# A change to a kernel

A Trainium2 kernel in raw Bass for eight cores. Each change is traced through the code before it is run; then its result is given, and at the end why.

## The inputs

From the reference program:

~~~python
D_MODEL = 1024
BATCH = 1
SEQ = 1024
DEPTH = 1
GRID_W = 64
CTX_LEN = 256
N_MLA_HEADS = 8
MLA_Q_RANK = 256
MLA_KV_RANK = 128
MLA_NOPE_DIM = 64
MLA_ROPE_DIM = 32
MLA_QK_DIM = MLA_NOPE_DIM + MLA_ROPE_DIM
MLA_V_DIM = 64
N_GLA_HEADS = 4
GLA_DK = 64
GLA_DV = 128
GLA_GATE_RANK = 16
GLA_GATE_NORM = 16.0
GLA_CHUNK = 64
D_FF = 2816
MACARON_WEIGHT = 0.5
Q_BLOCK = 128
ROPE_BASE = 10000.0
EPS = 1e-6
N_MOD = 9
D_MLA_OUT = N_MLA_HEADS * MLA_V_DIM
D_GLA_OUT = N_GLA_HEADS * GLA_DV
D_MIX = D_MLA_OUT + D_GLA_OUT
IN_SPLITS = (MLA_Q_RANK, MLA_KV_RANK + MLA_ROPE_DIM, N_GLA_HEADS * GLA_DK, N_GLA_HEADS * GLA_DK,
             D_GLA_OUT, D_GLA_OUT, 2 * GLA_GATE_RANK)
D_IN = 256 + 160 + 256 + 256 + 512 + 512 + 32
kernel_name = "hybrid_mla_gla_macaron_dit_block"
_drawn_inputs = setup_inputs
def setup_inputs(seed: int = 0) -> dict:
    key = jax.random.key(seed)
    ks = jax.random.split(key, 24)
    f32 = jnp.float32
    nrm = lambda k, shape, s: jax.random.normal(k, shape, f32) * s
    L, D = DEPTH, D_MODEL
    return {
        "x": nrm(ks[0], (BATCH, SEQ, D), 1.0),
        "c": nrm(ks[1], (BATCH, D), 1.0),
        "ctx": nrm(ks[2], (BATCH, CTX_LEN, D), 1.0),
        "c_ctx": nrm(ks[3], (D,), 1.0),
        "w_ada": nrm(ks[4], (L, D, N_MOD * D), 0.5 * D ** -0.5),
        "b_ada": nrm(ks[5], (L, N_MOD * D), 0.02),
        "norm_pre": 1.0 + nrm(ks[6], (L, 3, D), 0.05),
        "norm_post": 1.0 + nrm(ks[7], (L, 3, D), 0.05),
        "ffn1_w_in": nrm(ks[8], (L, D, 2 * D_FF), D ** -0.5),
        "ffn1_w_out": nrm(ks[9], (L, D_FF, D), D_FF ** -0.5),
        "ffn2_w_in": nrm(ks[10], (L, D, 2 * D_FF), D ** -0.5),
        "ffn2_w_out": nrm(ks[11], (L, D_FF, D), D_FF ** -0.5),
        "w_in": nrm(ks[12], (L, D, D_IN), D ** -0.5),
        "mla_q_norm": 1.0 + nrm(ks[13], (L, MLA_Q_RANK), 0.05),
        "mla_w_qb": nrm(ks[14], (L, MLA_Q_RANK, N_MLA_HEADS * MLA_QK_DIM), MLA_Q_RANK ** -0.5),
        "mla_kv_norm": 1.0 + nrm(ks[15], (L, MLA_KV_RANK), 0.05),
        "mla_w_kvb": nrm(ks[16], (L, MLA_KV_RANK, N_MLA_HEADS * (MLA_NOPE_DIM + MLA_V_DIM)), MLA_KV_RANK ** -0.5),
        "gla_w_a_fwd": nrm(ks[17], (L, GLA_GATE_RANK, N_GLA_HEADS * GLA_DK), GLA_GATE_RANK ** -0.5),
        "gla_b_a_fwd": nrm(ks[18], (L, N_GLA_HEADS * GLA_DK), 0.1),
        "gla_w_a_bwd": nrm(ks[19], (L, GLA_GATE_RANK, N_GLA_HEADS * GLA_DK), GLA_GATE_RANK ** -0.5),
        "gla_b_a_bwd": nrm(ks[20], (L, N_GLA_HEADS * GLA_DK), 0.1),
        "gla_norm": 1.0 + nrm(ks[21], (L, GLA_DV), 0.05),
        "w_out": nrm(ks[22], (L, D_MIX, D), D_MIX ** -0.5),
    }
def setup_inputs(seed=0):
    import zlib
    import numpy as np
    out = dict(_drawn_inputs(seed))
    spreads = {}
    factors = {'norm_post': 2.913,
     'mla_q_norm': 8.0,
     'mla_kv_norm': 8.0,
     'gla_b_a_fwd': 6.474,
     'gla_b_a_bwd': 6.363,
     'gla_norm': 20.797}
    for name, (base, spread) in spreads.items():
        noise = np.random.default_rng([zlib.crc32(name.encode()), seed]).standard_normal(out[name].shape)
        drawn = base * np.exp(spread * noise) if base else spread * noise
        out[name] = __import__('jax').numpy.asarray(drawn.astype(out[name].dtype))
    for name, factor in factors.items():
        out[name] = (out[name] * factor).astype(out[name].dtype)
    return out
~~~

## The kernel

This version passes the check below. Parts that the changes do not touch are left out, as marked.

~~~python
from contextlib import ExitStack
import numpy as np
import concourse.bass as bass
from concourse import mybir
CORES = 8
P = 128
D = 1024
DK = D // P
LAT = 1024
CTX = 256
TOK = LAT + CTX
FF = 2816
FJ = FF // P
# ... lines 14 to 42 left out
def build(nc, x_t, cond, cond_cols, w_shift, w_ada, b_ada, pre, post, f1_in, f1_out, f2_in, f2_out, w_ks, w_tm, w_ow,
          rope_wa, consts_d, mask_d, gnorm_d, w_qb, w_kvb, w_out, out):
    with ExitStack() as ctx:
# ... lines 46 to 50 left out
        def put(name, shape, dt, at=None):
            size = int(np.prod(shape[1:])) * (1 if dt == U8 else 4)
            at = plan["at"] if at is None else at
# ... lines 54 to 57 left out
        bank = ctx.enter_context(nc.psum_tensor("bank", [P, 8, BANK], F32))
# ... lines 59 to 85 left out
        b_hi = [put(f"b_hi{i}", [P, 4, BANK], F32R, at=kb(hi)) for i, (hi, _) in enumerate(B_AT)]
        b_lo = [put(f"b_lo{i}", [P, 4, BANK], F32R, at=kb(lo)) for i, (_, lo) in enumerate(B_AT)]
        bc_hi = put("bc_hi", [P, DK, CTX], F32R, at=kb(180))
        bc_lo = put("bc_lo", [P, DK, CTX], F32R, at=kb(188))
        b12_hi = put("b12_hi", [P, 4, BANK], F32R, at=kb(64))
        b12_lo = put("b12_lo", [P, 4, BANK], F32R, at=kb(104))
        x_11, x_12, x_21, x_22 = (put(f"x_{n}", [P, 4, BANK], F32, at=kb(at))
                                  for n, at in (("11", 112), ("12", 156), ("21", 164), ("22", 172)))
        x_ctx = put("x_ctx", [P, DK, CTX], F32, at=kb(132))
        t_12 = put("t_12", [P, 4, BANK], F32, at=kb(132))
        n1_sq = put("n1_sq", [P, 4, BANK], F32, at=kb(80))
        n1_r = put("n1_r", [P, 2, BANK], F32, at=kb(148))
        n1_rc = put("n1_rc", [P, CTX], F32, at=kb(198))
        w1_raw = put("w1_raw", [P, 2, 2, DK, P], F32, at=kb(72))
        comb = put("comb", [P, 4, 4, P], F32, at=kb(88))
        RING = 5
        RING_AT = (124, 128, 96, 100, 120)
        s_hi = [put(f"s_hi{i}", [P, 4, P], F32R, at=kb(RING_AT[i])) for i in range(RING)]
        s_lo = [put(f"s_lo{i}", [P, 4, P], F32R, at=kb(RING_AT[i] + 2)) for i in range(RING)]
        SUMS_AT = (("p1", 132), ("u2", 138), ("u3", 136), ("u4", 134), ("gt", 150))
        p1_f, u2_f, u3_f, u4_f, gt = (put(f"{n}_f", [P, BANK], F32, at=kb(at)) for n, at in SUMS_AT)
        u2_r, u3_r, u4_r, gt_r = (put(f"{n}_r", [P, BANK], F32R, at=kb(at)) for n, at in SUMS_AT[1:])
        v = put("v", [P, 2, TOK], F32, at=kb(140))
        v_r = put("v_r", [P, 2, TOK], F32R, at=kb(140))
        ada_w = put("ada_w", [P, D], F32, at=kb(152))
        assert plan["at"] == kb(156)
        w2s = put("w2s", [P, 2, 2, P], F32, at=kb(196))
        u_op = nc.dram_tensor("u_op", [7, PAIRS, P, BANK], F32).ap()
        uc_h, uc_l = (nc.dram_tensor(n, [FJ, P, CTX], F32).ap() for n in ("uc_h", "uc_l"))
        w2_s = nc.dram_tensor("w2_s", [4, PAIRS, P, BANK], F32).ap()
        res = [put(f"res{c}", [P, DK, w], F32, at=kb((0, 16, 32)[c])) for c, (_, w, _) in enumerate(CHUNKS)]
        a_hi = [put(f"a_hi{c}", [P, DK, w], F32R, at=kb((40, 72, 104)[c])) for c, (_, w, _) in enumerate(CHUNKS)]
        a_lo = [put(f"a_lo{c}", [P, DK, w], F32R, at=kb((56, 88, 112)[c])) for c, (_, w, _) in enumerate(CHUNKS)]
# ... lines 119 to 124 left out
        yc_hi, yc_lo = ([put(f"yc_{n}{i}", [P, D], F32R, at=kb(YC_AT[i] + at)) for i in range(YC_RING)]
                        for n, at in (("hi", 0), ("lo", 4)))
        yc_raw = [put(f"yc_raw{i}", [P, D], F32, at=kb(YC_AT[i] + 4)) for i in range(YC_RING)]
        ycu_hi, ycu_lo = ([put(f"ycu_{n}{i}", [P, CTX], F32R, at=kb(YC_AT[i] + at)) for i in range(YC_RING)]
                          for n, at in (("hi", 8), ("lo", 9)))
# ... lines 130 to 220 left out
        g1_raw, g1_lo = ([put(f"g1_{n}{i}", [P, DK, BANK], dt, at=kb((153, 104, 72, 88)[i])) for i in range(G_SLOTS)]
                         for n, dt in (("raw", F32), ("lo", F32R)))
        g1_hi = [put(f"g1_hi{i}", [P, DK, BANK], F32R, at=kb((11, 56)[i])) for i in range(2)]
        g2_raw, g2_lo = ([put(f"g2_{n}{i}", [P, 2, D], dt, at=kb((169, 40, 48, 144)[i])) for i in range(G_SLOTS)]
                         for n, dt in (("raw", F32), ("lo", F32R)))
# ... lines 226 to 234 left out
        def link(eng, name, ins):
            count[name] += 1
            ins.then_inc(link_sem[name], 1)
            eng.wait_ge(link_sem[name], count[name])
# ... lines 239 to 249 left out
        UNITS = [(t, 1) for t in range(2 * DK, 5 * DK)] + [(t, 0) for t in range(2 * DK, 9 * DK)]
# ... lines 251 to 259 left out
        UNIT_SLOTS = [(1, 2), (1, 3)] + [(n, i) for n in range(2, FJ) for i in range(4) if (n, i) != (7, 2)]
        UNIT_AT = {x: n for n, x in enumerate(UNIT_SLOTS[:len(UNITS)])}
        def ada_load(sp, n):
            if n == 0:
                sp.wait_ge(b_lo_s, B_LOWS)
# ... lines 265 to 303 left out
        def ada_unit(dve, n):
            t, c = UNITS[n]
            m, k = divmod(t, DK)
            if n == UNITS_C:
                dve.wait_ge(cond_silu, 4)
            dve.wait_ge(ada_in, 16 * (n + 1))
            modulation(dve, mods[:, m, k, c:c + 1], ada_w[:, :], cond_one[:, :], ada_w[:, :])
            if n == len(UNITS) - 1:
                dve.wait_ge(ada_mul, ADA_A + n + 1)
                ada_gains(dve, 2, 5, slice(0, 2), (1,), (0,))
                dve.wait_ge(gains_done, 3)
                ada_gains(dve, 5, 9, slice(0, 1), (2,), (1, 2))
# ... lines 316 to 330 left out
        class Norms:
            def __init__(self, n, room, steps, post_s, pre_s):
# ... lines 333 to 335 left out
                self.hi, self.lo, self.squared, self.summed, self.stat, self.rooted, self.scaled = (
                    sem(f"{n}_{x}") for x in ("hi", "lo", "squared", "summed", "stat", "rooted", "scaled"))
# ... lines 338 to 355 left out
        def norm_bank_claim(pe, q, n):
            if n < 4:
                pe.wait_ge(u_s, U_ADDS + (13, 26, 25, 26)[n])
# ... lines 359 to 397 left out
        def norm_high(act, q, c, k):
# ... lines 399 to 402 left out
            act.activation(a_hi[c][:, k], q.room.tmp[:, k % 2, 0:w], ACT.Identity,
                           bias=mods[:, 3 * q.pre_s, k, which:which + 1]).then_inc(q.hi, 1)
        def norm_scale(dve, q, n, k):
# ... lines 406 to 410 left out
            if kind == "pre" and pres >= 2:
                dve.wait_ge(q.lo, pres - 1)
# ... lines 413 to 417 left out
        def norm_low(dve, q, n, k):
            c = q.steps[n][1]
            _, w, which = CHUNKS[c]
            dve.wait_ge(q.hi, sum(x == "pre" for x, _ in q.steps[:n]) * DK + k + 1)
            dve.scalar_tensor_tensor(out=a_lo[c][:, k], in0=q.room.tmp[:, k % 2, 0:w],
                                     scalar=mods[:, 3 * q.pre_s, k, which:which + 1],
                                     in1=a_hi[c][:, k].bitcast(F32), op0=ALU.add,
                                     op1=ALU.subtract).then_inc(q.lo, 1)
        def norm_add(eng, q, n, k):
            c = q.steps[n][1]
            again, loads = x_again[c]
            eng.wait_ge(again, 16 * (loads + DK))
            eng.wait_ge(q.scaled, n * DK + k + 1)
            eng.tensor_tensor(res[c][:, k], res[c][:, k], xin[c][:, k], ALU.add).then_inc(q.added, 1)
        n2 = Norms("n2", room1, [(kind, c) for c in (0, 1, 2) for kind in ("post", "pre")], 0, 1)
        NCH, N2_STEPS = len(CHUNKS), len(n2.steps)
        H = FJ
# ... lines 435 to 441 stand in the diff
        x_in = [sem(f"x_in{p}") for p in range(3)]
        x_again = [(x_in[0], 2), (x_in[1], 1), (x_in[2], 2)]
        n1_sq_s, n1_stat, n1_root, n1_scaled, n1_shifted, t_s, b_hi_s, b_lo_s = (
            sem(n) for n in ("n1_sq_s", "n1_stat", "n1_root", "n1_scaled", "n1_shifted", "t_s", "b_hi_s", "b_lo_s"))
        w1_in = [sem(f"w1_in{i}") for i in range(2)]
        s_comb, s_hi_s, s_lo_s, p_mm, p1_s, u_s, silu_s, uo_s, uh_s, ul_s, ut_s = (
            sem(n) for n in ("s_comb", "s_hi", "s_lo", "p_mm", "p1", "u_add", "silu", "u_done", "u_high", "u_low",
# ... lines 449 to 465 stand in the diff
                return
            t0 = 0 if q == 0 else BANK
            for kh, x in enumerate((x_11, x_21) if q == 0 else (x_12, x_22)):
                sp.dma_start(x[:, :, :], x_t[:, 4 * kh:4 * kh + 4, t0:t0 + BANK]).then_inc(x_in[q], 16)
        def n1_x(q, k):
            if q == 1:
                return x_ctx[:, k]
            return ((x_11, x_21) if q == 0 else (x_12, x_22))[k // 4][:, k % 4]
        def n1_split(q, k):
            if q == 1:
                return bc_hi[:, k], bc_lo[:, k]
            hi, lo = (((b_hi[0], b_lo[0]), (b_hi[1], b_lo[1])) if q == 0 else
                      ((b12_hi, b12_lo), (b_hi[2], b_lo[2])))[k // 4]
            return hi[:, k % 4], lo[:, k % 4]
# ... lines 480 to 490 left out
        def n1_sum(pe, q, k):
            i = DK * q + k
            acc = n1_bank(q)
            pe.wait_ge(n1_sq_s, i + 1)
            pe.matmul(acc, ones[:, :], n1_sq[:, i % 4, 0:acc.shape[-1]], start=k == 0, stop=k == DK - 1)\
                .then_inc(n1_stat, 1)
# ... lines 497 to 507 left out
        def n1_high(act, q, k):
            act.wait_ge(n1_scaled, DK * q + k + 1)
            c = int(q == 1)
            act.activation(n1_split(q, k)[0], n1_x(q, k), ACT.Identity, bias=mods[:, 0, k, c:c + 1]).then_inc(b_hi_s, 1)
        def n1_low(dve, q, k):
            dve.wait_ge(b_hi_s, DK * q + k + 1)
            c = int(q == 1)
            hi, lo = n1_split(q, k)
            dve.scalar_tensor_tensor(out=lo, in0=n1_x(q, k), scalar=mods[:, 0, k, c:c + 1], in1=hi.bitcast(F32),
                                     op0=ALU.add, op1=ALU.subtract).then_inc(b_lo_s, 1)
        def n1_shift(act, q, k):
            act.wait_ge(b_lo_s, DK * q + k + 1)
            if q == 2 and k < 4:
                act.wait_ge(t_s, 1)
            x = n1_x(q, k)
            act.activation(x, x, ACT.Identity, bias=mods[:, 0, k, 0:1]).then_inc(n1_shifted, 1)
        def t_parts(i):
            return (t_12, t_12, x_12, x_22)[i - 3]
        def t_sum(dve, i):
            plus, minus_ = ((x_12, x_11), (x_22, t_12), (x_22, x_12), (x_21, t_12))[i - 3]
            dve.wait_ge(b_lo_s, 3 * DK)
            if i > 3:
                dve.wait_ge(n1_shifted, 4 * (i - 3))
                dve.wait_ge(b_lo_s, 3 * DK + 1)
                dve.wait_ge(t_s, i - 3)
            dve.tensor_tensor(flat(t_parts(i)), flat(plus), flat(minus_), ALU.subtract).then_inc(t_s, 1)
        def t_high(act, i):
            act.wait_ge(t_s, T_OF[i])
            if i == 4:
                act.wait_ge(p_mm, PLAIN)
            act.activation(flat(b_hi[i]), flat(t_parts(i)), ACT.Copy).then_inc(b_hi_s, 1)
        def t_low(dve, i):
            dve.wait_ge(b_hi_s, 3 * DK + T_OF[i])
            if i == 5:
                dve.wait_ge(t_s, 3)
            if i == 6:
                dve.wait_ge(t_s, 4)
            dve.tensor_tensor(flat(b_lo[i]), flat(t_parts(i)), flat(b_hi[i]).bitcast(F32), ALU.subtract)\
                .then_inc(b_lo_s, 1)
        def w1_load(sp, n):
            pair, half = divmod(n, 2)
            if n == 1:
                sp.wait_ge(n1_stat, DK * 3)
            if n >= 2:
                sp.wait_ge(s_lo_s, entry(n - 1, 0))
# ... lines 553 to 559 stand in the diff
        def s_sum(dve, n, i):
# ... lines 561 to 579 stand in the diff
        def s_low(dve, n, e):
            g = entry(n, e)
            dve.wait_ge(s_hi_s, g + 1)
            dve.tensor_tensor(s_lo[g % RING][:, :, :], s_source(n, e), s_hi[g % RING][:, :, :].bitcast(F32), ALU.subtract)\
                .then_inc(s_lo_s, 1)
        def s_of(n, e):
# ... lines 586 to 611 stand in the diff
            for k in range(4):
                last = split3(pe, bank[:, i], (hi[:, k], lo[:, k]), (b_hi[i][:, k], b_lo[i][:, k]), k == 0, k == 3)
            last.then_inc(p_mm, 1)
        def context_product(pe, n, tile):
            acc = bank[:, 7, tile * CTX:(tile + 1) * CTX]
            if n == 0:
                pe.wait_ge(b_lo_s, 2 * DK)
                pe.wait_ge(s_lo_s, 2 * tile + 2)
            elif tile:
                pe.wait_ge(s_lo_s, entry(n + 1, 0))
            elif n % 2:
                pe.wait_ge(silu_s, 5 * (n // 2 + 1))
# ... lines 624 to 640 stand in the diff
                for i in range(2, 7):
                    product(pe, n, i)
                context_product(pe, n, 1)
        BLOCKS = ((0, 0), (0, 1), (1, 1), (1, 0))
        def v_block(b, of=None):
            of = v if of is None else of
            if b == 4:
                return of[:, :, LAT:]
            tile, h = BLOCKS[b]
            return of[:, tile, h * BANK:(h + 1) * BANK]
        def ctx_bank():
            return bank[:, 7].rearrange("p (a t) -> p a t", t=CTX)
# ... lines 653 to 659 stand in the diff
            dve.tensor_tensor(v_block(4, v_r), v_block(4), uc_room.bitcast(F32), ALU.subtract).then_inc(ul_s, 1)
        def u_turn(dve, n, i):
            done, turned = 5 * (n // 2), 4 * (n // 2)
            dve.wait_ge(uo_s, done + (2, 3, 3, 4)[i])
            if i:
                dve.wait_ge(ut_s, turned + i)
            out, a, b = ((u4_f[:, :], v_block(1), v_block(0)), (v_block(1), v_block(2), v_block(1)),
                         (gt[:, :], v_block(2), u4_f[:, :]), (u3_f[:, :], v_block(3), gt[:, :]))[i]
            dve.tensor_tensor(out, a, b, ALU.subtract).then_inc(ut_s, 1)
        def rows_out(eng, b, pairs):
            if pairs:
                eng.wait_ge(u_out[b], (32 if b else 16) * pairs)
        def u_store(sp, n, b):
            pair = n // 2
            done, turned = 5 * pair, 4 * pair
            def row(i, src, of):
                sp.dma_start(u_op[i, pair], src).then_inc(u_out[of], 16)
            if b == 0:
                sp.wait_ge(uo_s, done + 1)
                row(0, v_block(0), 0)
# ... lines 680 to 682 left out
            elif b == 2:
                sp.wait_ge(uo_s, done + 3)
                row(2, v_block(2), 2)
                sp.wait_ge(ut_s, turned + 2)
                row(5, v_block(1), 1)
                sp.wait_ge(ut_s, turned + 3)
                row(4, gt[:, :], 2)
            elif b == 3:
                sp.wait_ge(uo_s, done + 4)
                row(1, v_block(3), 3)
                sp.wait_ge(ut_s, turned + 4)
                row(6, u3_f[:, :], 3)
            else:
                for x, src, dst in ((uh_s, uc_room.bitcast(F32), uc_h), (ul_s, v_block(4, v_r).bitcast(F32), uc_l)):
# ... lines 697 to 710 left out
            pool.dma_start(w2_s[:, p, :, x * P:(x + 1) * P].rearrange("k p m -> p k m"),
                           w2s[:, :, :, :].rearrange("p a h m -> p (a h) m")).then_inc(w2s_out, 16)
        def first_pool(pool):
            a11, a21, a12, a22 = (w2s[:, a, h] for a in range(2) for h in range(2))
            for i in range(len(PIECES)):
                w2s_load(pool, i)
                pool.wait_ge(w2s_in, 32 * (i + 1))
                link(pool, "pool", pool.tensor_tensor(a22, a21, a22, ALU.add))
                link(pool, "pool", pool.tensor_tensor(a21, a11, a21, ALU.subtract))
                link(pool, "pool", pool.tensor_tensor(a11, a22, a11, ALU.subtract))
                pool.tensor_tensor(a12, a12, a11, ALU.subtract).then_inc(w2s_done, 1)
                w2s_store(pool, i)
# ... lines 723 to 729 stand in the diff
                act.activation(p1_f[:, :], bank[:, 0], ACT.Copy).then_inc(p1_s, 1)
            def silu_plain(tile, h, steps):
                act.wait_ge(p_mm, steps)
                act.activation(v_block(BLOCKS.index((tile, h))), bank[:, PLAIN_BANK[tile + 2 * h]], ACT.Silu)\
                    .then_inc(silu_s, 1)
            def silu(n, b, adds):
                act.wait_ge(u_s, adds_before(n) + adds)
                act.activation(v_block(b), v_block(b), ACT.Silu).then_inc(silu_s, 1)
            def silu_ctx(n):
                act.wait_ge(p_mm, steps_before(n + 1) if n else 4)
                rows_out(act, 4, n // 2)
                act.activation(v_block(4), ctx_bank(), ACT.Silu).then_inc(silu_s, 1)
            act.preload_act_table_set("silu_and_others")
            s_high(act, 1, 0)
            silu_plain(0, 0, 1)
            silu_plain(1, 0, 2)
            silu_ctx(0)
            for k in range(4, DK):
                n1_shift(act, 2, k)
            t_high(act, 3)
            for k in range(4):
                n1_shift(act, 2, k)
            s_high(act, 1, 1)
            s_high(act, 1, 2)
# ... lines 754 to 782 stand in the diff
                    s_high(act, n + 1, 0)
                    s_high(act, n + 1, 1)
                if value:
                    silu(n, 1, 4)
                if n + 1 < H:
                    s_high(act, n + 1, 2)
                if value:
                    silu(n, 2, 6)
                    silu(n, 3, 7)
            for s in range(Y_LEAD):
                y_high(act, s)
            u_high(act, H - 1)
        def first_vector(dve):
            def plus(out, a, b):
                dve.tensor_tensor(out, a, bank[:, b], ALU.add).then_inc(u_s, 1)
            def place(n, b, own):
                if n % 2:
                    return own[:, :]
                rows_out(dve, b, n // 2)
                return v_block(b)
            def times(n, b, own, adds):
                if n % 2 == 0:
                    return
                dve.wait_ge(u_s, adds_before(n) + adds)
                dve.wait_ge(silu_s, 5 if n == 1 else 5 * (n // 2) + b + 1)
                dve.tensor_tensor(v_block(b), v_block(b), own[:, :], ALU.mult).then_inc(uo_s, 1)
            def times_ctx(n):
                dve.wait_ge(p_mm, steps_before(n + 1))
                dve.wait_ge(silu_s, 5 * (n // 2) + 5)
# ... lines 812 to 818 stand in the diff
                times(n, 0, gt, 1)
            def u2(n):
                dve.wait_ge(p_mm, steps_before(n) + STEP_OF[4] + 1)
                dve.wait_ge(u_s, adds_before(n))
                rows_out(dve, 4, n // 2)
                plus(u2_f[:, :], p1_f[:, :], 4)
            def u4(n):
                dve.wait_ge(u_s, adds_before(n) + 2)
                rows_out(dve, 1, n // 2)
                plus(u4_f[:, :], u2_f[:, :], 3)
            def c12(n):
                dve.wait_ge(u_s, adds_before(n) + 3)
                plus(place(n, 1, u4_f), u4_f[:, :], 2)
                times(n, 1, u4_f, 4)
            def u3(n):
                dve.wait_ge(p_mm, steps_before(n) + STEP_OF[5] + 1)
                dve.wait_ge(u_s, adds_before(n) + 2)
                rows_out(dve, 3, n // 2)
                plus(u3_f[:, :], u2_f[:, :], 5)
            def c22(n):
                dve.wait_ge(u_s, adds_before(n) + 5)
                plus(place(n, 2, gt), u3_f[:, :], 3)
                times(n, 2, gt, 6)
            def c21(n):
                dve.wait_ge(p_mm, steps_before(n) + STEP_OF[6] + 1)
# ... lines 844 to 887 stand in the diff
                    s_low(dve, n + 1, 0)
                unit(2)
                u2(n)
                u4(n)
                c12(n)
                if n + 1 < H:
                    s_low(dve, n + 1, 1)
                if not value:
                    u_turn(dve, n, 0)
                u3(n)
                c22(n)
                unit(3)
                if n + 1 < H:
                    s_low(dve, n + 1, 2)
                if not value:
                    u_turn(dve, n, 1)
                    u_turn(dve, n, 2)
                if n == H - 1:
# ... lines 906 to 908 left out
                if not value:
                    u_turn(dve, n, 3)
            y_low(dve, 2)
            times_ctx(H - 1)
            y_low(dve, 3)
            u_low(dve, H - 1)
        def first_sync(sp):
            w1_load(sp, 2)
            ada_load(sp, 0)
            for n in range(1, H):
                gate = n % 2 == 1
                def unit_load(i):
                    if (n, i) in UNIT_AT and UNIT_AT[n, i] + 1 < len(UNITS):
                        ada_load(sp, UNIT_AT[n, i] + 1)
                if n == H - 1:
# ... lines 924 to 930 left out
                if n + 2 < H:
# ... lines 932 to 934 left out
                if n == H - 1:
# ... lines 936 to 938 left out
                if n == H - 1:
# ... lines 940 to 942 left out
                if n == H - 1:
# ... lines 944 to 948 left out
            u_store(sp, H - 1, 3)
            y_load(sp, 6)
            y_load(sp, 7)
            u_store(sp, H - 1, 4)
            y_load(sp, 8)
        Y_LEAD, YC_LEAD = 4, 3
        Y_ORDER = (0, 1, 4, 5, 6, 3, 2)
        W2_PART = {0: (0, 0), 1: (1, 0), 6: (1, 1)}
        W2_SUM = {2: 2, 3: 3, 4: 0, 5: 1}
        YL = 7 * PAIRS
        NY = YL + FJ
        W2_BEFORE = DK // 2
# ... lines 961 to 967 stand in the diff
        def y_read(eng, s):
            if s < YL:
                q, p = divmod(s, PAIRS)
                if p == PAIRS - 1:
                    eng.wait_ge(y_full, 4 * (q + 1))
                else:
                    eng.wait_ge(p_mm, P_STEPS + s + 1 - q)
            else:
                eng.wait_ge(p_mm, P_STEPS + s + 1 - 7)
        def yc_load(sp, s):
            t = s - YL
            if t >= 4:
                y_read(sp, s - 4)
            for dst, src in ((ycu_hi, uc_h), (ycu_lo, uc_l)):
                sp.dma_start(dst[t % YC_RING][:, :].bitcast(F32), src[t]).then_inc(u_in[s % 4], 16)
        def y_load(sp, s):
            if s == 0:
                rows_out(sp, 0, H // 2 - 1)
                sp.wait_ge(s_lo_s, entry(H - 1, 0))
            elif s == 1:
                sp.wait_ge(s_lo_s, entry(H, 0))
            elif s == 3:
                sp.wait_ge(p_mm, steps_before(H - 1) + STEP_OF[4] + 1)
            elif s == 5:
                sp.wait_ge(p_mm, steps_before(H - 1) + STEP_OF[5] + 1)
            elif s == 6:
                sp.wait_ge(p_mm, steps_before(H))
            elif s == 7:
                sp.wait_ge(u_s, adds_before(H))
                rows_out(sp, 1, H // 2)
            elif s == 8:
                for b in range(5):
                    rows_out(sp, b, H // 2)
# ... lines 1001 to 1006 left out
            if s >= 4:
                sp.wait_ge(s_lo_s, W_SPLITS + s - 3)
                sp.wait_ge(b_lo_s, U_SPLITS + min(s - 3, YL))
# ... lines 1010 to 1015 left out
            q, p = divmod(s, PAIRS)
# ... lines 1017 to 1026 left out
        def y_high(act, s):
# ... lines 1028 to 1035 left out
            act.activation(yu_hi[t][:, :], yu_raw[t][:, :], ACT.Copy).then_inc(b_hi_s, 1)
        def y_low(dve, s):
            dve.wait_ge(s_hi_s, W_SPLITS + s + 1)
            if s >= YL:
                t = (s - YL) % YC_RING
                dve.tensor_tensor(yc_lo[t][:, :], yc_raw[t][:, :], yc_hi[t][:, :].bitcast(F32), ALU.subtract)\
                    .then_inc(s_lo_s, 1)
                return
            t = s % Y_RING
            dve.tensor_tensor(yw_lo[t][:, :], yw_raw[t][:, :], yw_hi[t][:, :].bitcast(F32), ALU.subtract)\
                .then_inc(s_lo_s, 1)
            dve.wait_ge(b_hi_s, U_SPLITS + s + 1)
            dve.tensor_tensor(yu_lo[t][:, :], yu_raw[t][:, :], yu_hi[t][:, :].bitcast(F32), ALU.subtract)\
                .then_inc(b_lo_s, 1)
# ... lines 1050 to 1056 stand in the diff
                if m < 3:
                    pe.wait_ge(u_s, adds_before(H - 1) + (2, 5, 7)[m])
                else:
                    pe.wait_ge(uo_s, 5 * (H // 2))
            elif q == 2:
                pe.wait_ge(p1_s, P1_COPIES + m + 1)
            else:
                pe.wait_ge(u_s, U_ADDS + 4 * (q - 3) + m + 1)
                if q == 6 and m == 0:
                    pe.wait_ge(n2.rooted, 1)
        def y_latent(pe, s):
            q, p = divmod(s, PAIRS)
            t = s % Y_RING
            pe.wait_ge(s_lo_s, W_SPLITS + s + 1)
            pe.wait_ge(b_lo_s, U_SPLITS + s + 1)
# ... lines 1072 to 1079 left out
            if p < PAIRS - 1:
                last.then_inc(p_mm, 1)
        def y_context(pe, s):
            j = s - YL
            t = j % YC_RING
            pe.wait_ge(s_lo_s, W_SPLITS + s + 1)
            pe.wait_ge(u_in[s % 4], 16 * u_loads(s))
            for m in range(DK):
                b = 4 + m // 2
                if j == 0 and m % 2 == 0:
                    claim(pe, ("yc", b))
                    pe.wait_ge(u_s, U_ADDS + 16 + m + 2)
# ... lines 1092 to 1097 left out
            if j < FJ - 1:
                last.then_inc(p_mm, 1)
        def y_product(pe, s):
            (y_latent if s < YL else y_context)(pe, s)
        def y_copy(act):
            for m in range(4):
                act.wait_ge(y_full, m + 1)
                act.activation(res[1][:, m], bank[:, m], ACT.Copy).then_inc(p1_s, 1)
        def y_add(dve, q, part=range(4)):
            def plus(out, a, b):
                dve.tensor_tensor(out, a, bank[:, b], ALU.add).then_inc(u_s, 1)
            for m in part:
                dve.wait_ge(y_full, 4 * q + m + 1)
                low, high = res[1][:, m], res[1][:, 4 + m]
                if q == 1:
                    dve.wait_ge(p1_s, P1_COPIES + m + 1)
                    plus(res[0][:, m], low, 4 + m)
                elif q == 2:
                    dve.wait_ge(u_s, U_ADDS + m + 1)
                    plus(low, low, m)
                elif q == 3:
                    dve.wait_ge(u_s, U_ADDS + 4 + m + 1)
                    plus(high, low, 4 + m)
                elif q == 4:
                    dve.wait_ge(u_s, U_ADDS + 8 + m + 1)
                    plus(res[0][:, 4 + m], high, m)
                elif q == 5:
                    dve.wait_ge(u_s, U_ADDS + 12 + m + 1)
                    plus(low, low, 4 + m)
                    plus(high, high, 4 + m)
                else:
                    dve.wait_ge(u_s, U_ADDS + 16 + 2 * m + 1)
                    plus(low, low, m)
        def y_ready(eng, c, k):
            if c == 2:
                freed(eng, ("yc", 4 + k // 2))
            else:
                eng.wait_ge(u_s, U_ADDS + ((k + 1 if k < 4 else 9 + k) if c == 0 else (25 + k if k < 4 else 10 + 2 * k)))
# ... lines 1136 to 1297 left out
        def full(eng, name):
            b, n = turns[name]
            eng.wait_ge(bank_full[b], n + 1)
            return bank[:, b]
        def freed(eng, name):
            b, n = turns[name]
            eng.wait_ge(bank_free[b], n + 1)
# ... lines 1305 to 1319 left out
        def wide_done(eng, name):
            g, n = wide_turns[name]
            eng.wait_ge(wide_full[g], n + 1)
            return flat(bank[:, 3 * g:3 * g + 3])
        def wide_freed(eng, name):
            g, n = wide_turns[name]
            eng.wait_ge(wide_free[g], n + 1)
# ... lines 1327 to 1345 left out
        wo_in, wo_hi_s, wo_lo_s, wo_mm = (sem(f"wo_{n}") for n in ("in", "hi", "lo", "mm"))
# ... lines 1347 to 1351 left out
        KS_LOADS, LOADS = 4, 20
# ... lines 1353 to 1356 left out
        def loaded(eng, slots, g):
            s, before = slots[g % G_SLOTS]
            eng.wait_ge(s, 16 * (before + g // G_SLOTS + 1))
# ... lines 1360 to 1368 left out
        def own_read(eng, r):
            if r % DK == DK - 1:
                full(eng, ("oa" if r < DK else "og", 0))
            else:
                eng.wait_ge(ow_mm, r + 1 - r // DK)
# ... lines 1374 to 1394 left out
        def raw_load(sp, l):
            if l == 0:
                sp.wait_ge(p_mm, steps_before(H))
# ... lines 1398 to 1407 left out
        def second_sync(sp):
            def tm_load(k):
                sp.dma_start(tm_raw[:, k], w_tm[k]).then_inc(tm_in[k % TM_IN][0], 16)
            def xin_load(c):
                c, k = c
                if c == 0 and k == 0:
                    sp.wait_ge(p_mm, steps_before(H))
# ... lines 1415 to 1477 left out
        def second_tensor(pe):
            def h(i):
                acc = claim(pe, ("h", i))
                pe.wait_ge(u_s, U_ADDS + 27 + i)
# ... lines 1482 to 1485 left out
            def kq(c, m, k):
# ... lines 1487 to 1492 left out
                if c == 2:
                    pe.wait_ge(n2.lo, 2 * DK + k + 1)
                elif k == 0:
                    pe.wait_ge(n2.lo, DK * (c + 1))
# ... lines 1497 to 1752 left out
        def second_scalar(act):
# ... lines 1754 to 1922 left out
            def g1_high(g, halves=HALVES):
                if halves[0] is HALVES[0]:
# ... lines 1925 to 1938 left out
            def own_high(r):
                hi, _, src = split_of(KS_LOADS + r)
# ... lines 1941 to 1943 left out
                copy(hi, src).then_inc(ow_hi_s, 1)
# ... lines 1945 to 2005 left out
        def minus_on(dve):
            def minus(dst, src, hi):
                return dve.tensor_tensor(dst, src, hi.bitcast(F32), ALU.subtract)
            def own_low(r):
                hi, lo, src = split_of(KS_LOADS + r)
                dve.wait_ge(ow_hi_s, r + 1)
                minus(lo, src, hi).then_inc(ow_lo_s, 1)
# ... lines 2013 to 2316 left out
        def second_pool(pool):
            pool.wait_ge(p_mm, steps_before(H))
            for l in range(KS_LOADS):
                hi, lo, src = split_of(l)
                pool.wait_ge(raw_in[l % RAW], 16 * (l // RAW + 1))
                link(pool, "pool", pool.tensor_copy(hi, src))
                pool.tensor_tensor(lo, src, hi.bitcast(F32), ALU.subtract).then_inc(ks_lo_s, 1)
# ... lines 2324 to 2383 left out
        def _(act):
# ... lines 2385 to 2393 left out
            for e in range(4):
                s_high(act, 0, e)
# ... lines 2396 to 2411 left out
        def _(pe):
            pe.wait_ge(filled, CONST_FILLS)
            for k in range(DK):
                n1_sum(pe, 0, k)
            shift_tensor(pe)
            for k in range(DK):
                n1_sum(pe, 1, k)
# ... lines 2419 to 2421 left out
        def _(dve):
            dve.wait_ge(consts_in, CONSTS)
            for k in range(DK):
                ada_a_tile(dve, k)
                if k == 5:
                    for e in range(4):
                        s_low(dve, 0, e)
            ada_a_finish(dve)
            shift_vector(dve)
            for i in range(3 * DK + 2):
                if i >= 2:
                    n1_low(dve, *divmod(i - 2, DK))
                if i < 3 * DK:
                    n1_scale(dve, *divmod(i, DK))
# ... lines 2436 to 2480 left out
    for core in range(CORES):
# ... lines 2482 to 2515 left out
~~~

## The check

Each version is built for the chip and then run in the instruction-level simulator with its race detector on. The run must end, and the outputs must be finite and agree with the reference within bounds. A version can fail by a data race, a semaphore race, a deadlock, NaN or inf, wrong values, a read of memory that it has not written, or a refusal by the build. The simulator fills memory that was never written with NaN and refuses most reads of bytes that still belong to an earlier tile. The race detector takes semaphore waits and drains, with what follows from them, as order. Queue order serves between TensorE's matmuls and transposes, except in the row-tile case below; on another engine it does not order a compute instruction's write after an earlier compute instruction's read, whatever the distance. It also counts as data races, when nothing orders them, two engines on one PSUM bank and 32-partition quadrant, reads included; two matmuls from different row tiles of one tiling mode into one bank and quadrant; and two Pool instructions in which different Q7 cores both read or both write the same 16 partitions, the cores being counted from each operand's start partition. A wait on an engine's compute instruction covers its earlier compute instructions. Most reads of SBUF or PSUM bytes last written under another tensor's name are refused, padding included.

## Change 1, to the kernel above

~~~diff
--- before.py
+++ after.py
@@ -435,7 +435,7 @@
         NS, NE, NU = 9, 8, 7
         STEP_OF = (0, 1, 3, 4, 5, 6, 7)
         LAST_USE = (2, 2, 3, 4, 5, 6, 8, 8)
-        PLAIN, LAST_PLAIN = 6, (4, 4, 5, 5)
+        PLAIN, LAST_PLAIN = 6, ((4, 4, 5, 5), (2, 2, 5, 5))
         S_AT = (None, None, 3, 0, 2, 1, None, None)
         T_OF = {3: 1, 4: 2, 5: 3, 6: 4}
         B_LOWS = 3 * DK + 4
@@ -449,17 +449,18 @@
                              "u_turned"))
         u_out = [sem(f"u_out{i}") for i in range(5)]
         def adds_before(n):
-            return NU * (n - 1)
+            return NU * max(n - 2, 0)
         def steps_before(n):
-            return PLAIN + NS * (n - 1) if n else 0
+            return PLAIN * min(n, 2) + NS * max(n - 2, 0)
         def entry(n, e):
-            return 4 + NE * (n - 1) + e if n else e
+            return 4 * min(n, 2) + NE * max(n - 2, 0) + e
         def entry_read(eng, g):
-            if g < 4:
-                eng.wait_ge(p_mm, LAST_PLAIN[g] + 1)
+            if g < 8:
+                n, e = divmod(g, 4)
+                eng.wait_ge(p_mm, steps_before(n) + LAST_PLAIN[n][e] + 1)
             else:
-                n, e = divmod(g - 4, NE)
-                eng.wait_ge(p_mm, steps_before(n + 1) + LAST_USE[e] + 1)
+                n, e = divmod(g - 8, NE)
+                eng.wait_ge(p_mm, steps_before(n + 2) + LAST_USE[e] + 1)
         def x_load(sp, q):
             if q == 1:
                 sp.dma_start(x_ctx[:, :, :], x_t[:, :, LAT:]).then_inc(x_in[1], 16)
@@ -553,7 +554,7 @@
             for i in range(2):
                 sp.dma_start(w1_raw[:, n % 2, i], f1_in[2 * (2 * pair + i) + half]).then_inc(w1_in[n % 2], 16)
         def s_source(n, e):
-            if n and S_AT[e] is not None:
+            if n >= 2 and S_AT[e] is not None:
                 return comb[:, S_AT[e]]
             tile, kh = {0: (0, 0), 1: (0, 1), 2: (1, 0), 3: (1, 1), 6: (1, 1), 7: (1, 0)}[e]
             return w1_raw[:, n % 2, tile, 4 * kh:4 * kh + 4]
@@ -561,19 +562,19 @@
             raw_ = w1_raw[:, n % 2]
             if i == 0:
                 dve.wait_ge(w1_in[n % 2], 32 * (n // 2 + 1))
-                if n > 1:
+                if n > 2:
                     dve.wait_ge(s_lo_s, entry(n, 0))
             if i >= 2:
-                dve.wait_ge(s_comb, 4 * (n - 1) + (1 if i == 2 else 3))
+                dve.wait_ge(s_comb, 4 * (n - 2) + (1 if i == 2 else 3))
             a, b, op = ((raw_[:, 1, 0:4], raw_[:, 1, 4:8], ALU.add), (raw_[:, 0, 0:4], raw_[:, 1, 0:4], ALU.subtract),
                         (comb[:, 0], raw_[:, 0, 0:4], ALU.subtract), (raw_[:, 0, 4:8], comb[:, 2], ALU.subtract))[i]
             dve.tensor_tensor(comb[:, i], a, b, op).then_inc(s_comb, 1)
         def s_high(act, n, e):
             g = entry(n, e)
-            if n == 0 or S_AT[e] is None:
+            if n < 2 or S_AT[e] is None:
                 act.wait_ge(w1_in[n % 2], 32 * (n // 2 + 1))
             else:
-                act.wait_ge(s_comb, 4 * (n - 1) + S_AT[e] + 1)
+                act.wait_ge(s_comb, 4 * (n - 2) + S_AT[e] + 1)
             if g >= RING:
                 entry_read(act, g - RING)
             act.activation(s_hi[g % RING][:, :, :], s_source(n, e), ACT.Copy).then_inc(s_hi_s, 1)
@@ -586,26 +587,29 @@
             g = entry(n, e) % RING
             return s_hi[g], s_lo[g]
         PLAIN_BANK = (0, 2, 3, 4)
-        def plain_block(pe, tile, h, beside=lambda k: None):
+        def plain_block(pe, n, tile, h, beside=lambda k: None):
             acc = bank[:, PLAIN_BANK[tile + 2 * h]]
+            if n:
+                pe.wait_ge(silu_s, (1, 2, 4, 5)[tile + 2 * h])
             for k in range(DK):
                 if k % 4 == 0:
-                    pe.wait_ge(s_lo_s, 2 * tile + k // 4 + 1)
-                pe.wait_ge(b_lo_s, 2 * DK * h + k + 1)
-                w_hi, w_lo = s_of(0, 2 * tile + k // 4)
+                    pe.wait_ge(s_lo_s, entry(n, 2 * tile + k // 4) + 1)
+                if n == 0:
+                    pe.wait_ge(b_lo_s, 2 * DK * h + k + 1)
+                w_hi, w_lo = s_of(n, 2 * tile + k // 4)
                 last = split3(pe, acc, (w_hi[:, k % 4], w_lo[:, k % 4]), n1_split(2 * h, k), k == 0, k == DK - 1)
                 beside(k)
             last.then_inc(p_mm, 1)
         def product(pe, n, i):
             step = STEP_OF[i]
             pe.wait_ge(s_lo_s, entry(n, i) + 1)
-            if n == 1:
+            if n == 2:
                 if i in T_OF:
                     pe.wait_ge(b_lo_s, 3 * DK + T_OF[i])
                 if i in (0, 2, 3, 4):
-                    pe.wait_ge(silu_s, {0: 1, 2: 2, 3: 4, 4: 5}[i])
+                    pe.wait_ge(uo_s, {0: 1, 2: 4, 3: 2, 4: 3}[i])
             elif i == 0:
-                pe.wait_ge(p1_s, n - 1)
+                pe.wait_ge(p1_s, n - 2)
             else:
                 pe.wait_ge(u_s, adds_before(n - 1) + (0, 1, 4, 6, 2, 5, 7)[i])
             hi, lo = s_of(n, i)
@@ -624,17 +628,23 @@
             else:
                 pe.wait_ge(uo_s, 5 * (n // 2))
             for k in range(DK):
-                hi, lo = s_of(n, (((0, 1), (7, 6)) if n else ((0, 1), (2, 3)))[tile][k // 4])
+                hi, lo = s_of(n, (((0, 1), (7, 6)) if n >= 2 else ((0, 1), (2, 3)))[tile][k // 4])
                 last = split3(pe, acc, (hi[:, k % 4], lo[:, k % 4]), (bc_hi[:, k], bc_lo[:, k]), k == 0, k == DK - 1)
             last.then_inc(p_mm, 1)
         def first_tensor(pe):
-            plain_block(pe, 0, 0, beside=lambda k: n1_sum(pe, 2, k))
-            plain_block(pe, 1, 0)
+            plain_block(pe, 0, 0, 0, beside=lambda k: n1_sum(pe, 2, k))
+            plain_block(pe, 0, 1, 0)
             context_product(pe, 0, 0)
             context_product(pe, 0, 1)
-            plain_block(pe, 0, 1)
-            plain_block(pe, 1, 1)
-            for n in range(1, H):
+            plain_block(pe, 0, 0, 1)
+            plain_block(pe, 0, 1, 1)
+            plain_block(pe, 1, 0, 0)
+            plain_block(pe, 1, 0, 1)
+            context_product(pe, 1, 0)
+            context_product(pe, 1, 1)
+            plain_block(pe, 1, 1, 1)
+            plain_block(pe, 1, 1, 0)
+            for n in range(2, H):
                 product(pe, n, 0)
                 product(pe, n, 1)
                 context_product(pe, n, 0)
@@ -653,7 +663,10 @@
         uc_room = u2_r[:, :].rearrange("p (a t) -> p a t", t=CTX)
         def u_high(act, n):
             act.wait_ge(uo_s, 5 * (n // 2) + 5)
-            act.wait_ge(u_s, adds_before(n) + 5)
+            if n == 1:
+                act.wait_ge(b_lo_s, B_LOWS)
+            else:
+                act.wait_ge(u_s, adds_before(n) + 5)
             act.activation(uc_room, v_block(4), ACT.Copy).then_inc(uh_s, 1)
         def u_low(dve, n):
             dve.wait_ge(uh_s, n // 2 + 1)
@@ -723,7 +736,7 @@
         def first_scalar(act):
             def p1(n):
                 act.wait_ge(p_mm, steps_before(n) + 1)
-                if n == 1:
+                if n == 2:
                     act.wait_ge(b_lo_s, B_LOWS)
                 else:
                     act.wait_ge(u_s, adds_before(n - 1) + 2)
@@ -754,29 +767,27 @@
             silu_plain(0, 1, 5)
             silu_plain(1, 1, 6)
             s_high(act, 1, 3)
-            s_high(act, 1, 4)
+            t_high(act, 4)
             for k in range(4, DK):
                 n1_shift(act, 0, k)
-            for i in (4, 5, 6):
-                t_high(act, i)
-            for n in range(1, H):
+            s_high(act, 2, 0)
+            t_high(act, 5)
+            s_high(act, 2, 1)
+            s_high(act, 2, 2)
+            t_high(act, 6)
+            for n in range(2, H):
                 value = n % 2 == 0
-                if n > 1 and not value:
+                if not value:
                     silu_ctx(n - 1)
-                if n > 1:
-                    s_high(act, n, 3)
-                    s_high(act, n, 4)
+                s_high(act, n, 3)
+                s_high(act, n, 4)
                 if value:
                     u_high(act, n - 1)
-                if n == 1:
-                    for e in (5, 6, 7):
-                        s_high(act, n, e)
                 p1(n)
                 if value:
                     silu(n, 0, 1)
-                if n > 1:
-                    for e in (5, 6, 7):
-                        s_high(act, n, e)
+                for e in (5, 6, 7):
+                    s_high(act, n, e)
                 if n == 7:
                     cond_latent_again(act)
                 if n + 1 < H:
@@ -812,7 +823,7 @@
                 dve.tensor_tensor(v_block(4), v_block(4), ctx_bank(), ALU.mult).then_inc(uo_s, 1)
             def c11(n):
                 dve.wait_ge(p_mm, steps_before(n) + 2)
-                dve.wait_ge(p1_s, n)
+                dve.wait_ge(p1_s, n - 1)
                 if n % 2:
                     rows_out(dve, 2, n // 2)
                 plus(place(n, 0, gt), p1_f[:, :], 1)
@@ -844,44 +855,56 @@
                 dve.wait_ge(u_s, adds_before(n) + 6)
                 plus(place(n, 3, u3_f), u3_f[:, :], 6)
                 times(n, 3, u3_f, 7)
+            def times_plain(b):
+                tile, h = BLOCKS[b]
+                dve.wait_ge(p_mm, steps_before(1) + (1, 2, 5, 6)[b])
+                dve.wait_ge(silu_s, 5)
+                dve.tensor_tensor(v_block(b), v_block(b), bank[:, PLAIN_BANK[tile + 2 * h]], ALU.mult).then_inc(uo_s, 1)
+            def unit_one(i):
+                ada_unit(dve, UNIT_AT[1, i])
             t_sum(dve, 3)
             s_low(dve, 1, 0)
-            for i in range(4):
-                s_sum(dve, 1, i)
             t_low(dve, 3)
             t_sum(dve, 4)
-            s_low(dve, 1, 1)
-            s_low(dve, 1, 2)
+            for e in (1, 2, 3):
+                s_low(dve, 1, e)
             t_low(dve, 4)
             t_sum(dve, 5)
-            s_low(dve, 1, 3)
-            s_low(dve, 1, 4)
+            for i in range(4):
+                s_sum(dve, 2, i)
+            s_low(dve, 2, 0)
+            times_plain(0)
             t_low(dve, 5)
             t_sum(dve, 6)
+            times_plain(1)
+            s_low(dve, 2, 1)
             t_low(dve, 6)
-            for n in range(1, H):
+            s_low(dve, 2, 2)
+            u_turn(dve, 1, 0)
+            unit_one(2)
+            times_plain(2)
+            u_turn(dve, 1, 1)
+            u_turn(dve, 1, 2)
+            times_plain(3)
+            u_turn(dve, 1, 3)
+            unit_one(3)
+            for n in range(2, H):
                 value = n % 2 == 0
                 def unit(i):
                     if (n, i) in UNIT_AT:
                         ada_unit(dve, UNIT_AT[n, i])
                 if value:
                     times_ctx(n - 1)
-                if n > 1:
-                    s_low(dve, n, 3)
-                    s_low(dve, n, 4)
+                s_low(dve, n, 3)
+                s_low(dve, n, 4)
                 unit(0)
                 if value:
                     u_low(dve, n - 1)
-                if n == 1:
-                    for e in (5, 6, 7):
-                        s_low(dve, n, e)
                 c11(n)
-                if n > 1:
-                    s_low(dve, n, 5)
-                    s_low(dve, n, 6)
+                s_low(dve, n, 5)
+                s_low(dve, n, 6)
                 unit(1)
-                if n > 1:
-                    s_low(dve, n, 7)
+                s_low(dve, n, 7)
                 if n + 1 < H:
                     for i in range(4):
                         s_sum(dve, n + 1, i)
@@ -961,7 +984,7 @@
         w2_in = [*ada_a_in, *shift_in]
         u_in = [sem(f"u_in{i}") for i in range(4)]
         y_full = sem("y_full")
-        W_SPLITS, U_SPLITS, P_STEPS, P1_COPIES, U_ADDS = entry(H, 0), B_LOWS, steps_before(H), H - 1, adds_before(H)
+        W_SPLITS, U_SPLITS, P_STEPS, P1_COPIES, U_ADDS = entry(H, 0), B_LOWS, steps_before(H), H - 2, adds_before(H)
         def u_loads(s):
             return sum(1 if x < YL else 2 for x in range(s % 4, s + 1, 4))
         U_LOADS = [u_loads(max(s for s in range(NY) if s % 4 == i)) for i in range(4)]
@@ -1050,7 +1073,7 @@
         def y_claim(pe, q, m):
             if q == 0:
                 if m == 0:
-                    pe.wait_ge(p1_s, H - 1)
+                    pe.wait_ge(p1_s, P1_COPIES)
                 else:
                     pe.wait_ge(u_s, adds_before(H - 1) + (1, 4, 6)[m - 1])
             elif q == 1:
~~~

### Trace

1. The hunks in order.
- `LAST_PLAIN` becomes two rows. `PLAIN` stays 6.
- `adds_before`, `steps_before`, `entry` and `entry_read` are re-based for two plain units (`u_s`, `p_mm`, `s_lo_s`, 5-slot ring).
- `s_source`, `s_sum` and `s_high` start combining at n=2 (`comb`, `s_comb`).
- `plain_block` gains `n` and waits on `silu_s` (banks 0, 2, 3, 4).
- `product` waits on `uo_s` for n=2.
- `context_product` picks plain entries for n<2 (bank 7).
- `first_tensor` runs six plain steps for n=1.
- `u_high(1)` waits on `b_lo_s`.
- `first_scalar` and `p1` are reordered, and `t_high(4)` moves before the x_21 shifts.
- `c11`, the new `times_plain`, and the DVE order change.
- `P1_COPIES` becomes H-2, used in `y_claim`.

2. Counts. `steps_before` gives 0, 6, 12, 21. `entry(n,0)` gives 0, 4, 8, 17. `adds_before` gives 0 for n=0..2, then 7. At the end H=22: steps 12+180=192, entries 8+160=168, adds 140. `p1` runs for n=2..21, which is 20 copies = H-2, and `c11` waits `p1_s` for n-1. These agree.

3. Is a ring slot rewritten too early? For n=1 the steps are (0,0), (0,1), ctx0, ctx1, (1,1), (1,0). Entries 4 and 5 are last read at index 2, entries 6 and 7 at index 5, which matches `(2, 2, 5, 5)`. g=8 waits for entry 3 (`p_mm` 6), g=9 for entry 4 (9), g=11 for entry 6 (12), g=13 for entry 8 (15). The last trip uses the same 9-step period. Closed by `entry_read`.

4. Banks. n=0 increments `silu_s` in the order (0,0), (1,0), ctx, (0,1), (1,1), so `(1, 2, 4, 5)[tile + 2 * h]` covers banks 0, 2, 3, 4. `times_plain(b)` waits `p_mm` 7, 8, 11, 12, which are the steps of BLOCKS 0..3. `product(2)` waits `{0: 1, 2: 4, 3: 2, 4: 3}`: bank 0 was read by b0, bank 2 by b3, bank 3 by b1, bank 4 by b2. Context n=1 waits `silu_s` 5, and n=2 waits `uo_s` 5 after `times_ctx(1)`. No conflict. `times_plain` has one PSUM input, which the Trainium skill's PSUM page permits.

5. Weights. `w1_load(2)` waits `s_lo_s` 4 and `w1_load(3)` waits 8, so the raw slot is free each time. `s_sum(2,·)` waits `w1_in[0]` for 64, then `s_comb` 1 and 3. For n=3 it waits entry 17, after every `comb` reader of n=2. Closed.

6. Turns on DVE. `u_turn(1,0)` writes `u4_f` at 134, inside `t_12` (132 to 140), which `t_sum(6)` reads. Could this be a write after read with nothing between? `u_turn(1,0)` waits `uo_s` 2, incremented by `times_plain(1)`, which is queued after `t_sum(6)`. That wait covers it. Turns 1 to 3 wait `uo_s` 3, 3, 4 and `ut_s` 1, 2, 3. `u_high(1)` writes 138 to 140 after `b_lo_s` 28, also after `t_sum(6)`. Closed.

7. Deadlock? ACT runs `s_high(1,3)` at `p_mm` 6, then `t_high(4)`, the shifts, `s_high(2,0)`, `t_high(5)`, `s_high(2,1)` at `p_mm` 9, `s_high(2,2)` with `s_comb` 4, and `t_high(6)`. DVE issues `s_low(1,1..3)` before `t_low(4)`, `s_sum(2,·)` before `s_low(2,0)`, and `times_plain(0)` needs only `p_mm` 7. PE reaches 9 with entries up to 5. `unit_one(2)` needs `ada_load(0)`, which waits `b_lo_s` 28, reached at the earlier `t_low(6)`. The rest of the sync loop is left out. The printed waits form no cycle.

8. Activation operands. `plain_block(1,·,1)` reads `n1_split(2, k)`: `b12_hi` and `b12_lo` for k<4, at kb 64 to 72 and 104 to 112. Before the change the last such read was step 6. Now (1,0,1) reads them at step 8 and (1,1,1) at step 11. Who writes those bytes in between? `t_high` and `t_low` fill `b_hi[3..6]` and `b_lo[3..6]`, whose `B_AT` line is left out. Can their place be bounded from printed addresses?

9. The seven pairs take 14 x 8 = 112 KiB and stay live through all products. Other storage used during the products: `w1_raw` 72 to 88, `comb` 88 to 96, ring 96 to 104 and 120 to 132, sums, `v`, `gt` and `ada_w` 132 to 156, `bc` 180 to 196, `w2s` 196 to 198. What remains below 196 is 0 to 72, 104 to 120 and 156 to 180: 72+16+24 = 112 KiB exactly. Above 198, at most 10 KiB remain of the usable 208, so at most one 8 KiB block could sit there. Therefore at least one of the `b12` blocks, and with a tight packing both, is reused by a pair. Pairs 0 to 2 cannot be the ones, since `b12` is live together with their first values, which leaves pairs 3 to 6.

10. The old ordering line shows the same reuse: `if i == 4: act.wait_ge(p_mm, PLAIN)`. A copy from `t_12` to `b_hi[4]` needs no matmul count unless it, or a later write, lands on plain-step operands. `PLAIN` is still 6, the end of n=0.

11. Does another wait raise this to 11? Before `t_high(4)`, ACT has waited at most `p_mm` 6, and DVE before `t_low(4)` no more. `t_high(5)` follows `s_high(2,0)` (6). `t_low(5)` follows `times_plain(0)` (7). `t_high(6)` follows `s_high(2,1)` and `s_high(2,2)` (9). `t_low(6)` follows `times_plain(1)` (8) and a split that implies 9. None reaches 11, so whichever of pairs 4 to 6 owns the bytes, its write is unordered against step 11's read, and for pairs 4 and 5 against step 8 too. The suspicion stands.

12. Remaining places. `rows_out` at n=2 waits for one pair's stores before rewriting `v` blocks and `u2_f`. `times(3,·)` waits `silu_s` 6 to 9, matching n=2's order. `y_claim` waits for 20 copies, all produced. No further fault.

13. The counter arithmetic, banks, ring and turns hold. The fault is the unchanged `PLAIN` wait in `t_high(4)`: an ACT or DVE write over `b12_hi`/`b12_lo` overlaps TensorE reads by the second plain unit with no semaphore between them. Wrong sums could follow, but the race detector should report the unordered access first. The exact pair depends on the hidden `B_AT`, though every placement that fits leaves the race. The forecast is a data race.

Verdict before the run: it fails with a data race (chance of passing: 6 in 100).

### Result

The version failed with a data race.

~~~text
RaceCondition: Single-core race (core 0)
READ(b12_hi_83) without proper synchronization with prior op WRITE(b_hi4_71) which is Activation instruction #81, but this READ is only synchronized with Activation instructions through #78.
Prior Instruction I-2315 : ACT Activation wait:S[p_mm]>=6 out=[dt.float32r@b_hi4_71_set:[[2048, 128], [1, 2048]]] in=[dt.float32@t_12_90_set:[[2048, 128], [1, 2048]], 0, 1, 0] func=ActivationFunctionType.Copy  update:S[b_hi_s]++1
Current Instruction I-4479 :  PE Matmult wait:S[s_lo]>=5 out=[dt.float32@bank_set+1536:[[4096, 128], [1, 512]]] in=[dt.float32r@b12_hi_83_set:[[2048, 128], [1, 512]], dt.float32r@s_hi4_100_set:[[512, 128], [1, 128]]] start_tensor_calc=True stop_tensor_calc=False tile_size=(128, 128) tile_position=(0, 0) 
~~~

## Trying a fix

Step 11 found this fault. I-2315 is t_high(4) at `p_mm` 6, writing `b_hi4`; I-4479 is plain_block(1, 0, 1), with `s_lo` 5, bank 3 and `b12_hi`. The copy must wait for 11, when plain_block(1, 1, 1) has finished the last `b12` read.

~~~diff
--- before.py
+++ after.py
@@ -536,5 +536,5 @@
             act.wait_ge(t_s, T_OF[i])
             if i == 4:
-                act.wait_ge(p_mm, PLAIN)
+                act.wait_ge(p_mm, steps_before(2) - 1)
             act.activation(flat(b_hi[i]), flat(t_parts(i)), ACT.Copy).then_inc(b_hi_s, 1)
         def t_low(dve, i):
~~~

Count 11 orders both `b12` blocks' last reads before `t_high(4)`; later copies follow on ACT, and `t_low(4)` to `t_low(6)` follow through `b_hi_s`. Steps 7 to 11 need `silu_s` 5 and `s_lo_s` 8, whose producers all precede the stalled copy on ACT and DVE, so no cycle forms there. The hidden sync loop and any race that the first report hid remain the risk, but the printed waits make a pass likely. Chance of passing: 84 in 100.

The patched version failed with a data race.

~~~text
RaceCondition: Single-core race (core 0)
WRITE(yw_raw4_168) without proper synchronization with prior op READ(s_lo2_103) which is PE instruction #2955, but this WRITE is only synchronized with PE instructions through #2940. The current op is SDMA packets on HWDGE queue of SP (qSPDynamicHW) engines 0,1,2,3,4,5,6,7,8,9,10,11,12,13,14,15 (#253 on engine 0).
Prior Instruction I-7547 :  PE Matmult out=[dt.float32@bank_set+3840:[[4096, 128], [1, 256]]] in=[dt.float32r@bc_hi_81_set:[[2048, 128], [1, 256]], dt.float32r@s_lo2_103_set:[[512, 128], [1, 128]]] start_tensor_calc=False stop_tensor_calc=False tile_size=(128, 128) tile_position=(0, 0) 
[cut]
~~~

### A second try, on top of the first

The first fault is gone; another that it hid now shows. SP writes `yw_raw4` over `s_lo2`, still read by I-7547, a context matmul (`bc_hi`, `bank` from 3840); the rest is cut. `NE` is 8, so step 2's entry counts are wrong. In unit H-1 an entry had slot `(164 + e) % 5`; change 1's `entry` makes it `(160 + e) % 5`. Slot 2 held entry 3, last read at step index 4; now it holds entry 7, read until index 8. The printed `y_load` wait at s=3, `STEP_OF[4] + 1`, covers only index 5; `yw_raw4` likely relies on it. A repair must restore the old slots. Moving one load would leave other hidden overlays, and a new `RING_AT` would disturb early ones, so the ring turns at entry 8.

~~~diff
--- before.py
+++ after.py
@@ -554,4 +554,6 @@
             for i in range(2):
                 sp.dma_start(w1_raw[:, n % 2, i], f1_in[2 * (2 * pair + i) + half]).then_inc(w1_in[n % 2], 16)
+        def ring_slot(g):
+            return (g if g < entry(2, 0) else g + 4) % RING
         def s_source(n, e):
             if n >= 2 and S_AT[e] is not None:
@@ -577,13 +579,13 @@
                 act.wait_ge(s_comb, 4 * (n - 2) + S_AT[e] + 1)
             if g >= RING:
-                entry_read(act, g - RING)
-            act.activation(s_hi[g % RING][:, :, :], s_source(n, e), ACT.Copy).then_inc(s_hi_s, 1)
+                entry_read(act, g - (1 if g == entry(2, 0) else RING))
+            act.activation(s_hi[ring_slot(g)][:, :, :], s_source(n, e), ACT.Copy).then_inc(s_hi_s, 1)
         def s_low(dve, n, e):
             g = entry(n, e)
             dve.wait_ge(s_hi_s, g + 1)
-            dve.tensor_tensor(s_lo[g % RING][:, :, :], s_source(n, e), s_hi[g % RING][:, :, :].bitcast(F32), ALU.subtract)\
+            dve.tensor_tensor(s_lo[ring_slot(g)][:, :, :], s_source(n, e), s_hi[ring_slot(g)][:, :, :].bitcast(F32), ALU.subtract)\
                 .then_inc(s_lo_s, 1)
         def s_of(n, e):
-            g = entry(n, e) % RING
+            g = ring_slot(entry(n, e))
             return s_hi[g], s_lo[g]
         PLAIN_BANK = (0, 2, 3, 4)
~~~

From unit 2 on every entry regains its old slot. Entry 8 takes slot 2 from entry 7 and waits for `p_mm` 12; entries 9 to 12 follow occupants 3 to 6, and the period of five resumes, so the existing waits cover them. Step 12 needs only `silu_s` 2 and `s_lo_s` 8, so the longer wait closes no cycle. Hidden users of the ring or a further late-phase race remain possible. Chance of passing: 83 in 100.

The patched version passed the check.

The pass confirms the two patches together; try 2's ring hunk was never run without try 1's, and nothing ran on a chip. Together they cure both races. `t_high(4)` is now ordered after steps 7 to 11. Entry 8's copy follows it on ACT, so the second patch adds only step 12 to what that copy waits for. "`NE` is 8, so step 2's entry counts are wrong": only 17 is. Try 2's reasons against moving one load and against a new `RING_AT` guess at left-out lines. "A repair must restore the old slots" is too strong: a later matmul count before the load of `yw_raw4` would also order this write. Whether other loads would then need one cannot be read from the printed lines.

## Why change 1 failed

The deciding rule is the check's: between two engines only waits, and what follows from them, are order. Before the change `act.wait_ge(p_mm, PLAIN)` outlasted the last `b12` reads. The Trainium skill's overview agrees that engines are independent and that unsynced access to one memory is a real hazard. A chip could therefore compute wrong sums.

The second fault falls under the same rule, for a DMA write after TensorE reads. A fixed matmul count protects a reused ring slot only while the slot's last occupant has been read by that count. Before the change, entry 3 was the last occupant of slot 2 in unit H-1, and its last use at step index 4 came before the count in `y_load`. That the load of `yw_raw4` rests on the wait at s=3 is inferred, because the lines that issue it are left out. The shorter entry sequence moved a later-read entry there.

The trace in hindsight. The trace reached the first cause. Steps 8 to 11 decided it. It missed the second: step 3's "Closed by `entry_read`" compares ring entries with each other, not with the storage that later takes their bytes, and the run contradicts step 12's "No further fault" and step 13's claim that the ring holds. Step 13's claim that the counter arithmetic holds also fails, by the slip in step 2.

Step 2 is false in "`entry(n,0)` gives 0, 4, 8, 17": `NE` is 8, so n=3 gives 16. Its 168 at the end is right. Step 5 repeats the slip in "For n=3 it waits entry 17"; the wait is for 16. Step 7's "`times_plain(0)` needs only `p_mm` 7" omits `dve.wait_ge(silu_s, 5)`.

Steps 8 and 9 rested on the left-out `B_AT` and inferred the reuse by space. The first result settles that pair 4's high block overlaps `b12_hi`; no message says who reuses `b12_lo`. Step 7's freedom from deadlock rested partly on left-out sync lines; the patched version ran to its end.

To carry over. When a change adds later reads of a buffer that other tensors reuse, or shifts which ring slot an entry takes, recompute every fixed count that guards the reuse, here `act.wait_ge(p_mm, PLAIN)` and the `y_load` waits, against the new last reader.
